# Batched matrix product of x and w by Strassen-Winograd recursion

A Trainium2 kernel in Tile, and a series of changes to it. Each change is traced through the code, then its result is given.

The difference of the cumulative sum is x itself, so the kernel computes x times w on 128 row tiles of 128 rows. Row tiles 0 to 2 are multiplied in bf16 while w streams into the eight W tiles, and their x parts rest in halves of W not yet fetched until the TensorEngine turns them into xP. Tile 3 is multiplied once w has been narrowed to f16 in place, and the remaining tiles run in groups of four: one Winograd level for g = 4, two levels from g = 8 on. The recursion keeps its weight differences in W and `inner`, its partial products in eight PSUM banks, and its results in four single-slot C tags that rotate from group to group. Data dependences traced in code order give the waits, and `after` adds a fixed issue order on the ACT, DVE and SP queues.

## The reference

~~~python
import numpy as np
def setup_inputs():
    B, S, D = 8, 2048, 2048
    return {
        "x": np.random.randn(B, S, D).astype(np.float32),
        "w": np.random.randn(D, D).astype(np.float32),
    }
def reference(x, w):
    cs = np.cumsum(x, axis=1)
    diff = cs - np.concatenate([np.zeros((cs.shape[0], 1, cs.shape[2]), dtype=np.float32), cs[:, :-1, :]], axis=1)
    return np.matmul(diff, w).astype(np.float32)
import numpy as _np_drawn
_drawn = setup_inputs
def setup_inputs():
    _np_drawn.random.seed(236103818)
    return _drawn()
~~~

## The kernel

This version passes the check below.

~~~python
from contextlib import ExitStack
import concourse.bass as bass
import concourse.tile as tile
from concourse import bass_isa, bass_utils, mybir
from concourse._compat import with_exitstack
from concourse.bass import ds, ts
@with_exitstack
def kernel_body(
    ctx: ExitStack,
    tc: tile.TileContext,
    x: bass.AP,
    w: bass.AP,
    out: bass.AP,
):
    nc = tc.nc
    P = 128
    B, S, D = x.shape
    M = B * S
    K = D
    N = D
    KO = K // P
    KH = KO // 2
    NH = N // 2
    NB = 512
    f16 = mybir.dt.float16
    bf16 = mybir.dt.bfloat16
    f32 = mybir.dt.float32
    ADD = mybir.AluOpType.add
    SUB = mybir.AluOpType.subtract
    MUL = mybir.AluOpType.mult
    MAX = mybir.AluOpType.max
    AX = mybir.AxisListType
    COPY = mybir.ActivationFunctionType.Copy
    ABS = mybir.ActivationFunctionType.Abs
    TOP = 2048.0
    ROW = 4000.0
    TINY = 1e-34
    EARLY = 3
    PLAIN = EARLY + 1
    KQ = KO // 4
    x2 = x.rearrange("b s d -> (b s) d")
    out2 = out.rearrange("b s d -> (b s) d")
    const = ctx.enter_context(tc.tile_pool(name="const", bufs=1))
    W = [const.tile([P, 4 * NH], f32, name=f"W{k}") for k in range(KH)]
    whole = [t.rearrange("p (a h n) -> p a h n", a=2, h=2) for t in W]
    pieces = [
        t.bitcast(f16).rearrange("p (i n j c) -> p i j n c", i=4, j=2, c=NB) for t in W
    ]
    B11, T1, B12, T2, B21, T3, B22, T4 = (
        [p[:, i // 2, i % 2] for p in pieces] for i in range(8)
    )
    wmax = const.tile([P, 2 * KO], f32, name="wmax")
    wred = const.tile([P, 1], f32, name="wred")
    uw = const.tile([P, 1], f32, name="uw")
    uinv = const.tile([P, 1], f32, name="uinv")
    fin = ctx.enter_context(tc.tile_pool(name="fin", bufs=2))
    small = ctx.enter_context(tc.tile_pool(name="small", bufs=6))
    xtpool = ctx.enter_context(tc.tile_pool(name="xT", bufs=2))
    psum = ctx.enter_context(tc.tile_pool(name="ps", bufs=1, space=bass.MemoryType.PSUM))
    def bank(i):
        return psum.tile([P, NB], f32, name=f"b{i}")
    def bring(t):
        xf = fin.tile([P, K], f32, name="fin")
        return xf, nc.sync.dma_start(xf, x2[ds(t * P, P), :])
    def measure(xf, waste):
        m = small.tile([P, 1], f32, name="m")
        return m, nc.scalar.activation(
            waste.bitcast(f16), xf, ABS, scale=1.0 / ROW, accum_out=m
        )
    def invert(m):
        s = small.tile([P, 1], f32, name="s")
        nc.vector.tensor_scalar(m, m, TINY, None, MAX)
        return s, nc.vector.reciprocal(s, m)
    def narrow(xf, s):
        xh = xf.bitcast(f16)[:, :K]
        return xh, nc.scalar.activation(xh, xf, COPY, scale=s)
    def place(t):
        if t % 2 == 0:
            return [xtpool.tile([P, KO, P], f16, name="xT")]
        return [xtpool.tile([P, KH, P], f16, name=f"xT{h}") for h in range(2)]
    def turn_over(xT, xh):
        n = K // len(xT)
        return [
            nc.sync.dma_start_transpose(a, xh[:, ds(i * n, n)])
            for i, a in enumerate(xT)
        ][-1]
    def prepare(t, waste, xf=None):
        if xf is None:
            xf, _ = bring(t)
        else:
            nc.sync.dma_start(xf, x2[ds(t * P, P), :])
        m, _ = measure(xf, waste)
        s, _ = invert(m)
        xh, _ = narrow(xf, s)
        xT = place(t)
        turn_over(xT, xh)
        return m, xT
    with tc.tile_pool(name="ring", bufs=7) as ring, tc.tile_pool(
        name="o", bufs=6
    ) as opool, tc.tile_pool(name="first", bufs=1) as first:
        eye = first.tile([P, P], bf16, name="eye")
        number = [first.tile([P, P], f32, name=f"number{i}") for i in range(3)]
        nc.vector.memset(number[0], 1.0)
        nc.vector.tensor_tensor_scan(
            number[1], number[0], number[0], 0.0, MUL, ADD
        )
        nc.vector.transpose(number[2], number[1])
        for i in range(0, P, 32):
            own = ds(i, 32)
            nc.vector.tensor_scalar(
                eye[own, :],
                number[1][own, :],
                number[2][own, i : i + 1],
                None,
                mybir.AluOpType.is_equal,
            )
        xP = first.tile([P, EARLY, KO, P], bf16, name="xP")
        def resting(q, r):
            return whole[KH - 1 - q][:, r // 2, 1, ds(r % 2 * NB, NB)]
        def load_x(q):
            for r in range(EARLY):
                nc.sync.dma_start(
                    resting(q, r), x2[ds(r * P, P), ds(q * KQ * P, KQ * P)]
                )
        def turn(t, xf, i):
            v = bank(6 + i % 2).bitcast(bf16)[:, :NB]
            xb = ring.tile([P, NB], bf16, name="xb", bufs=3)
            nc.vector.tensor_copy(xb, xf)
            for kk in range(KQ):
                at = ds(kk * P, P)
                nc.tensor.transpose(v[:, at], xb[:, at], eye)
            t = t.rearrange("p k m -> p (k m)")
            if i % 2 == 0:
                nc.scalar.copy(t, v)
            else:
                nc.vector.tensor_copy(t, v)
        def turn_x(q):
            for r in range(EARLY):
                turn(xP[:, r, ds(q * KQ, KQ), :], resting(q, r), q * EARLY + r)
        wb = {}
        def fetch(h, ko):
            wt = whole[ko % KH][:, ko // KH, h, :]
            nc.sync.dma_start(wt, w[ds(ko * P, P), ds(h * NH, NH)])
        def taken(h, ko):
            wt = whole[ko % KH][:, ko // KH, h, :]
            i = h * KO + ko
            b = wb[h, ko] = ring.tile([P, NH], bf16, name="wb")
            nc.scalar.copy(b, wt)
            engine = nc.vector
            engine.tensor_reduce(
                wmax[:, i : i + 1], wt, AX.X, MAX, apply_absolute_value=True
            )
        def plain(h, r, ko):
            for n in range(NH // NB):
                nc.tensor.matmul(
                    ps[r][n],
                    xP[:, r, ko, :],
                    wb[h, ko][:, ds(n * NB, NB)],
                    start=(ko == 0),
                    stop=(ko == KO - 1),
                )
        def put(c, rows, columns):
            nc.gpsimd.dma_start(out2[rows, columns], c)
        def plain_out(h, r):
            for n in range(2):
                if h == 0:
                    c = opool.tile([P, NB], f32, name="o")
                else:
                    c = ring.tile([P, NH], bf16, name="wb").bitcast(f32)
                if r % 2 == 0:
                    nc.scalar.copy(c, ps[r][n])
                else:
                    nc.vector.tensor_copy(c, ps[r][n])
                done.append((c, ds(r * P, P), ds(h * NH + n * NB, NB)))
        load_x(0)
        done = []
        for h in range(2):
            ps = [[bank(2 * r + n) for n in range(2)] for r in range(EARLY)]
            for ko in range(KO - KQ):
                if h == 0 and ko == KQ:
                    for q in range(1, 4):
                        load_x(q)
                fetch(h, ko)
                if h == 0 and ko == 0:
                    turn_x(0)
                if h == 0 and KQ <= ko < KQ + 3:
                    turn_x(ko - KQ + 1)
                taken(h, ko)
                for r in range(EARLY):
                    plain(h, r, ko)
            for ko in range(KO - KQ, KO):
                fetch(h, ko)
            if h == 1:
                late, _ = bring(EARLY)
            for ko in range(KO - KQ, KO):
                taken(h, ko)
            if h == 1:
                late_x = first.tile([P, KO, P], bf16, name="late")
                for q in range(4):
                    turn(late_x[:, ds(q * KQ, KQ), :], late[:, ds(q * NB, NB)], q)
                nc.vector.tensor_reduce(wred, wmax, AX.X, MAX)
                last = nc.gpsimd.partition_all_reduce(uw, wred, P, bass_isa.ReduceOp.max)
                nc.vector.tensor_scalar(uw, uw, TINY, 1.0 / TOP, MAX, MUL)
                nc.vector.reciprocal(uinv, uw)
                with tc.issue_after(last.ins):
                    for c, rows, columns in done:
                        put(c, rows, columns)
                done = []
            for r in range(EARLY):
                for ko in range(KO - KQ, KO):
                    plain(h, r, ko)
                plain_out(h, r)
        for c, rows, columns in done:
            put(c, rows, columns)
        def block(dst, a, h, k, engine):
            src = whole[k][:, a, h, :].rearrange("p (n c) -> p n c", c=NB)
            if engine is nc.vector:
                nc.vector.tensor_scalar(dst[k], src, uinv, None, MUL)
            else:
                nc.scalar.activation(dst[k], src, COPY, scale=uinv)
        def less(dst, p, q):
            for k in range(KH):
                nc.vector.tensor_tensor(dst[k], p[k], q[k], SUB)
        there = xP.rearrange("p r k m -> p (r k m)")
        waste = there[:, 2 * K :]
        got = {}
        got[PLAIN] = prepare(PLAIN, waste)
        for k in range(KH):
            block(B11, 0, 0, k, nc.vector if k % 2 else nc.scalar)
            block(B12, 0, 1, k, nc.vector)
        got[PLAIN + 1] = prepare(PLAIN + 1, waste, there[:, : 2 * K].bitcast(f32))
        for k in range(KH):
            block(B21, 1, 0, k, nc.vector)
        got[PLAIN + 2] = prepare(PLAIN + 2, waste)
        for k in range(KH):
            block(B22, 1, 1, k, nc.vector if k < 5 else nc.scalar)
        V, X = ([bank(i + n) for n in range(2)] for i in (6, 0))
        for a in range(2):
            for h in range(2):
                for k in range(KH):
                    for n in range(NH // NB):
                        nc.tensor.matmul(
                            (V, X)[h][n],
                            late_x[:, a * KH + k, :],
                            ((B11, B12), (B21, B22))[a][h][k][:, n, :],
                            start=(a == 0 and k == 0),
                            stop=(a == 1 and k == KH - 1),
                        )
        rows = ds(EARLY * P, P)
        for h in range(2):
            for n in range(2):
                c = opool.tile([P, NB], f32, name="o")
                nc.scalar.activation(c, (V, X)[h][n], COPY, scale=uw)
                put(c, rows, ds(h * NH + n * NB, NB))
        less(T1, B12, B11)
    class Part:
        def __init__(self, ap):
            self.all = ap
        def __getitem__(self, k):
            return self.all[:, k // 4, ds(k % 4 * P, P)]
        def half(self, n):
            return Quarter(self.all[:, n, :])
    class Quarter:
        def __init__(self, ap):
            self.all = ap
        def __getitem__(self, k):
            return self.all[:, ds(k * P, P)]
    S1, S2, S4g, S4h, S0 = (Part(B12[j]) for j in range(5))
    inpool = ctx.enter_context(tc.tile_pool(name="inner", bufs=1))
    inner = inpool.tile([P, 30, NB], f16, name="inner")
    spare = [inner[:, j, :] for j in range(30)]
    spare += [B12[k][:, n, :] for k in range(5, KH) for n in range(2)]
    def quarters(b):
        return *([spare.pop() for _ in range(4)] for _ in range(3)), *(
            [t[:, n, :] for t in b[4 * a : 4 * a + 4]] for a in range(2) for n in range(2)
        )
    in2, in3, in4 = quarters(B21), quarters(B22), quarters(T4)
    cpool = ctx.enter_context(tc.tile_pool(name="C", bufs=1))
    def product(ps, a, b, first):
        for k in range(KH):
            for n in range(NH // NB):
                nc.tensor.matmul(
                    ps[n],
                    a[k],
                    b[k][:, n, :],
                    start=(first and k == 0),
                    stop=(k == KH - 1),
                    skip_group_check=True,
                )
    def product_in(ps, a, b, first):
        for k in range(4):
            nc.tensor.matmul(
                ps, a[k], b[k], start=(first and k == 0), stop=(k == 3), skip_group_check=True
            )
    last = {}
    def after(engine, ask):
        if engine in last:
            with tc.issue_after(last[engine].ins):
                said = ask()
        else:
            said = ask()
        last[engine] = said[-1] if isinstance(said, tuple) else said
        return said
    def both(ps):
        return ps.unsqueeze(1).to_broadcast([P, 2, NB])
    def halves(c):
        return c.rearrange("p (n c) -> p n c", c=NB)
    def pieces_of(dst, ps):
        if isinstance(ps, list):
            return [(dst[:, ds(n * NB, NB)], ps[n]) for n in range(2)]
        return [(dst, ps)]
    def keep(dst, ps, scale):
        for c, p in pieces_of(dst, ps):
            after("act", lambda: nc.scalar.activation(c, p, COPY, scale=scale))
    def add(dst, ps, scale):
        for c, p in pieces_of(dst, ps):
            after(
                "dve", lambda: nc.vector.scalar_tensor_tensor(c, p, scale, c, MUL, ADD)
            )
    def put(c, t, h):
        after(
            "sp", lambda: nc.sync.dma_start(out2[ds(t * P, P), ds(h * NH, NH)], c)
        )
    def total(dst, p, q, op):
        after("dve", lambda: nc.vector.tensor_tensor(dst.all, p.all, q.all, op))
    def less(dst, p, q):
        for k in range(len(dst)):
            after("dve", lambda: nc.vector.tensor_tensor(dst[k], p[k], q[k], SUB))
    def less_in(Q1, Q2, Q4, t11, t12, t21, t22):
        less(Q1, t12, t11)
        less(Q2, t22, Q1)
        less(Q4, t21, Q2)
    def less_in3(Q1, Q2, Q4, t11, t12, t21, t22):
        less(t12, t22, t12)
    def new_c(slot):
        return cpool.tile([P, NH], f32, name=f"c{slot}")
    END = M // P
    came = {}
    units = {}
    def fetch_x(t):
        if t < END:
            came[t], _ = after("sp", lambda: bring(t))
    def weigh(t, slot):
        if t < END:
            xf = came.pop(t)
            m, _ = after("act", lambda: measure(xf, new_c(slot)))
            got[t] = m, None, xf
    def weigh_in(t, ps):
        if t < END:
            xf = came.pop(t)
            m = small.tile([P, 1], f32, name="m")
            m4 = small.tile([P, 4], f32, name="m4")
            for i in range(4):
                at = ds(i * NB, NB)
                after(
                    "act",
                    lambda: nc.scalar.activation(
                        ps[i % 2],
                        xf[:, at],
                        ABS,
                        scale=1.0 / ROW,
                        accum_out=m4[:, i : i + 1],
                    ),
                )
            after("dve", lambda: nc.vector.tensor_reduce(m, m4, AX.X, ADD))
            got[t] = m, None, xf
    def scale_of(t):
        if t < END:
            m, _, xf = got[t]
            s, _ = after("dve", lambda: invert(m))
            came[t] = xf, s
    def ready(t):
        if t < END:
            if t not in came:
                scale_of(t)
            xf, s = came[t]
            xh, _ = after("act", lambda: narrow(xf, s))
            came[t] = xh
    def turn(t):
        if t < END:
            xT, xh = place(t), came[t]
            got[t] = got[t][0], xT
            after("sp", lambda: turn_over(xT, xh))
    def unit(t):
        u = small.tile([P, 1], f32, name="u")
        after("dve", lambda: nc.vector.tensor_scalar(u, got[t][0], uw, None, MUL))
        return u
    def parts(t):
        xT = got[t][1]
        if len(xT) == 1:
            xT = xT[0][:, :KH, :], xT[0][:, KH:, :]
        return [Part(a.rearrange("p (n k) m -> p n (k m)", n=2)) for a in xT]
    def sums_in(a, b, first, second):
        a11, a12, a21, a22 = a.half(0), a.half(1), b.half(0), b.half(1)
        s1, s2, s3, s4 = (p.half(n) for p in (first, second) for n in range(2))
        def half_one():
            total(s1, a21, a22, ADD)
            total(s2, s1, a11, SUB)
        def half_two():
            total(s3, a11, a21, SUB)
            total(s4, a12, s2, SUB)
        return half_one, half_two, (a11, a12, a22, s1, s2, s3, s4)
    def inner_product(A, Q, banks, Cg, Ch, ug, uh, between=None):
        a11, a12, a22, s1, s2, s3, s4 = A
        Q1, Q2, Q4, t11, Q3, t21, t22 = Q
        q, e, y, z = banks
        product_in(q, a11, t11, True)
        add(Cg[:, :NB], q, ug)
        product_in(y, a12, t21, True)
        add(Cg[:, :NB], y, ug)
        if between:
            between(0)
        product_in(e, s1, Q1, True)
        product_in(q, s2, Q2, False)
        add(Cg[:, NB:], q, ug)
        if between:
            between(1)
        product_in(z, s4, t22, True)
        add(Cg[:, NB:], z, ug)
        add(Cg[:, NB:], e, ug)
        product_in(y, a22, Q4, True)
        add(Ch[:, :NB], y, uh)
        add(Ch[:, NB:], e, uh)
        if between:
            between(2)
        product_in(q, s3, Q3, False)
        add(halves(Ch), both(q), uh)
    def sums(t0, S4=None):
        A11, A12 = parts(t0)
        A21, A22 = parts(t0 + 1)
        total(S1, A21, A22, ADD)
        total(S2, S1, A11, SUB)
        total(A21, A11, A21, SUB)
        if S4:
            total(S4, A12, S2, SUB)
        return A21
    def group_plain(g, X, Y, Z, V, a, b, c, d):
        h = g + 2
        ug, uh = unit(g), unit(h)
        A11g, A12g = parts(g)
        A11h, A12h = parts(h)
        A21g, A22g = parts(g + 1)
        product(X, A11g, B11, True)
        C11g = new_c(a)
        keep(C11g, X, ug)
        product(V, A12g, B21, True)
        less(T2, B22, T1)
        less(T3[:2], B22[:2], B12[:2])
        total(S1, A21g, A22g, ADD)
        total(S2, S1, A11g, SUB)
        product(Y, A11h, B11, True)
        C11h = new_c(b)
        keep(C11h, Y, uh)
        weigh(h + 1, d)
        scale_of(h + 1)
        add(C11g, V, ug)
        total(A21g, A11g, A21g, SUB)
        put(C11g, g, 0)
        ready(h + 1)
        turn(h + 1)
        fetch_x(h + 4)
        less(T3[2:], B22[2:], B12[2:])
        product(Z, A12h, B21, True)
        add(C11h, Z, uh)
        put(C11h, h, 0)
        vg, vh = unit(g + 1), unit(h + 1)
        total(S4g, A12g, S2, SUB)
        less(T4, B21, T2)
        product(X, S2, T2, False)
        C12g = new_c(c)
        keep(C12g, X, ug)
        weigh(g + 4, d)
        scale_of(g + 4)
        product(Z, S1, T1, True)
        C22 = new_c(d)
        keep(C22, Z, vg)
        ready(g + 4)
        turn(g + 4)
        fetch_x(g + 5)
        product(X, A21g, T3, False)
        add(C22, X, vg)
        put(C22, g + 1, 1)
        A22h = parts(h + 1)[1]
        S3h = sums(h, S4h)
        product(Z, S4g, B22, False)
        add(C12g, Z, ug)
        put(C12g, g, 1)
        product(X, A22g, T4, False)
        C21 = new_c(b)
        keep(C21, X, vg)
        put(C21, g + 1, 0)
        weigh(h + 4, a)
        scale_of(h + 4)
        product(Y, S2, T2, False)
        C12h = new_c(a)
        keep(C12h, Y, uh)
        ready(h + 4)
        turn(h + 4)
        fetch_x(h + 5)
        less_in(*in2)
        less_in3(*in2)
        product(Z, S1, T1, True)
        C22 = new_c(d)
        keep(C22, Z, vh)
        weigh(g + 5, b)
        scale_of(g + 5)
        product(Y, S3h, T3, False)
        add(C22, Y, vh)
        put(C22, h + 1, 1)
        ready(g + 5)
        turn(g + 5)
        product(Z, S4h, B22, False)
        add(C12h, Z, uh)
        put(C12h, h, 1)
        fetch_x(g + 8)
        less_in(*in3)
        product(Y, A22h, T4, False)
        C21 = new_c(c)
        keep(C21, Y, vh)
        put(C21, h + 1, 0)
    def group(g, X, Y, Z, V, a, b, c, d):
        h = g + 2
        second = g == PLAIN + 4
        A11g, A12g = parts(g)
        A11h, A12h = parts(h)
        A21g, A22g = parts(g + 1)
        banks = V + Z
        q, e, y, z = banks
        if second:
            product(X, A11g, B11, True)
            units[g], units[h] = unit(g), unit(h)
        u = ug, uh = units.pop(g), units.pop(h)
        C11g = new_c(a)
        keep(C11g, X, ug)
        S3g = sums(g, S4g)
        if second:
            weigh(h + 1, c)
            ready(h + 1)
            less_in(*in4)
        turn(h + 1)
        fetch_x(h + 4)
        product(Y, A11h, B11, True)
        C11h = new_c(b)
        keep(C11h, Y, uh)
        weigh_in(g + 4, V)
        scale_of(g + 4)
        vg, vh = unit(g + 1), unit(h + 1)
        A21h, A22h = parts(h + 1)
        product(X, S2, T2, False)
        C12g = new_c(c)
        keep(C12g, X, ug)
        one, two, A2 = sums_in(A12g, A12h, S4h, S0)
        one()
        two()
        product(Z, S1, T1, True)
        C22 = new_c(d)
        keep(C22, Z, vg)
        add(C12g, Z, ug)
        total(S1, A21h, A22h, ADD)
        total(A21h, A11h, A21h, SUB)
        total(S2, S1, A11h, SUB)
        S3h = A21h
        product(X, S3g, T3, False)
        add(C22, X, vg)
        put(C22, g + 1, 1)
        ready(g + 4)
        def between_2(i):
            if i == 0:
                turn(g + 4)
            if i == 1:
                weigh(h + 4, d)
            if i == 2:
                put(C11g, g, 0)
                fetch_x(g + 5)
                ready(h + 4)
        inner_product(A2, in2, banks, C11g, C11h, *u, between_2)
        if second:
            less_in3(*in3)
            less_in3(*in4)
        total(S4h, A12h, S2, SUB)
        turn(h + 4)
        put(C11h, h, 0)
        fetch_x(h + 5)
        one, two, A3 = sums_in(S4g, S4h, S0, S3g)
        one()
        two()
        product(Y, S2, T2, False)
        C12h = new_c(d)
        keep(C12h, Y, uh)
        product(Z, S1, T1, True)
        C22 = new_c(a)
        keep(C22, Z, vh)
        add(C12h, Z, uh)
        weigh(g + 5, b)
        one, two, A4 = sums_in(A22g, A22h, S1, S2)
        def between_3(i):
            if i == 2:
                put(C12g, g, 1)
                scale_of(g + 5)
                ready(g + 5)
        def seven():
            product(Y, S3h, T3, False)
            add(C22, Y, vh)
            put(C22, h + 1, 1)
        def four():
            a11, a12, a22, s1, s2, s3, s4 = A4
            Q1, Q2, Q4, t11, Q3, t21, t22 = in4
            C21g, C21h = new_c(b), new_c(c)
            product_in(X[0], a12, t21, False)
            product_in(q, a11, t11, True)
            product_in(X[1], s4, t22, False)
            keep(C21g, X, vg)
            turn(g + 5)
            fetch_x(g + 8)
            add(C21g[:, :NB], q, vg)
            product_in(e, s1, Q1, True)
            add(C21g[:, NB:], e, vg)
            product_in(Y[0], a22, Q4, False)
            keep(C21h, Y, vh)
            product_in(q, s2, Q2, False)
            add(C21g[:, NB:], q, vg)
            put(C21g, g + 1, 0)
            weigh(h + 5, d)
            if g + 4 < END:
                product(X, parts(g + 4)[0], B11, True)
            add(C21h[:, NB:], e, vh)
            product_in(q, s3, Q3, False)
            scale_of(h + 5)
            for t in (g + 4, h + 4) if g + 4 < END else ():
                units[t] = unit(t)
            add(halves(C21h), both(q), vh)
            put(C21h, h + 1, 0)
            ready(h + 5)
        def four_last():
            a11, a12, a22, s1, s2, s3, s4 = A4
            Q1, Q2, Q4, t11, Q3, t21, t22 = in4
            C21g, C21h = new_c(b), new_c(c)
            product_in(q, a11, t11, True)
            keep(C21g[:, :NB], q, vg)
            product_in(X[0], a12, t21, False)
            add(C21g[:, :NB], X[0], vg)
            product_in(X[1], s4, t22, False)
            keep(C21g[:, NB:], X[1], vg)
            product_in(e, s1, Q1, True)
            add(C21g[:, NB:], e, vg)
            keep(C21h[:, NB:], Y[1], vh)
            add(C21h[:, NB:], e, vh)
            product_in(q, s2, Q2, False)
            add(C21g[:, NB:], q, vg)
            put(C21g, g + 1, 0)
            product_in(Y[0], a22, Q4, False)
            keep(C21h[:, :NB], Y[0], vh)
            product_in(q, s3, Q3, False)
            for n in range(2):
                at = ds(n * NB, NB)
                add(C21h[:, at], q, vh)
                nc.scalar.dma_start(out2[ds((h + 1) * P, P), at], C21h[:, at])
        inner_product(A3, in3, banks, C12g, C12h, *u, between_3)
        put(C12h, h, 1)
        one()
        two()
        seven()
        (four if g + 4 < END else four_last)()
    fetch_x(PLAIN + 3)
    fetch_x(PLAIN + 4)
    banks = [bank(i) for i in range(8)]
    banks = [banks[i : i + 2] for i in range(0, 8, 2)]
    slots = 0, 1, 2, 3
    for g in range(PLAIN, END, 4):
        (group_plain if g == PLAIN else group)(g, *banks, *slots)
        a, b, c, d = slots
        slots = (b, d, a, c) if g == PLAIN else (a, d, b, c)
_INS = ['x', 'w']
_OUTS = [((8, 2048, 2048), 'float32')]
def kernel(**inputs):
    import numpy as _np
    import concourse.bacc as _bacc
    import concourse.tile as _tile
    from concourse import mybir as _mybir
    from concourse.bass_utils import run_bass_kernel_spmd as _run
    nc = _bacc.Bacc("TRN2", target_bir_lowering=False, num_devices=1)
    arrays, args = {}, []
    for name in _INS:
        a = _np.ascontiguousarray(inputs[name])
        if a.dtype.kind in "iu":
            a = a.astype(_np.int64)
        arrays[f"in_{name}_dram"] = a
        args.append(nc.dram_tensor(f"in_{name}_dram", a.shape, _mybir.dt.from_np(a.dtype), kind="ExternalInput").ap())
    for i, (shape, dtype) in enumerate(_OUTS):
        dt = _mybir.dt.from_np(_np.dtype(dtype))
        args.append(nc.dram_tensor(f"out_{i}_dram", shape, dt, kind="ExternalOutput").ap())
    with _tile.TileContext(nc) as tc:
        kernel_body(tc, *args)
    r = _run(nc, [arrays], core_ids=[0])
    got = tuple(r.results[0][f"out_{i}_dram"] for i in range(len(_OUTS)))
    return got[0]
~~~

## The check

Each version is built for the chip and then run in the instruction-level simulator with its race detector on. The run must end, and the outputs must be finite and agree with the reference within bounds. A version can fail by a data race (a PSUM bank conflict among them), a semaphore race, a deadlock, NaN or inf, wrong values, a read of memory that it has not written, or a refusal by the build. The simulator fills memory that was never written with NaN and refuses most reads of bytes that still belong to an earlier tile. Tile gives a tile its slot at its first write; tiles of one tag take their slots in the order in which the code first writes them, while other ready work may be reordered; a deadlock over slots is found when the kernel is built.

## Change 1, to the kernel above

This one passes the check and is taken as given; some later changes start from it.

~~~diff
--- before.py
+++ after.py
@@ -605,7 +605,7 @@
         def four():
             a11, a12, a22, s1, s2, s3, s4 = A4
             Q1, Q2, Q4, t11, Q3, t21, t22 = in4
-            C21g, C21h = new_c(b), new_c(c)
+            C21g, C21h = new_c(b), new_c(c if g + 4 < END else a)
             product_in(X[0], a12, t21, False)
             product_in(q, a11, t11, True)
             product_in(X[1], s4, t22, False)
~~~

## Change 2, on top of change 1

~~~diff
--- before.py
+++ after.py
@@ -181,13 +181,13 @@
                     for q in range(1, 4):
                         load_x(q)
                 fetch(h, ko)
-                if h == 0 and ko == 0:
+                if h == 0 and ko % KQ == 0 and ko == 0:
                     turn_x(0)
-                if h == 0 and KQ <= ko < KQ + 3:
-                    turn_x(ko - KQ + 1)
                 taken(h, ko)
                 for r in range(EARLY):
                     plain(h, r, ko)
+                if h == 0 and ko % KQ == 2:
+                    turn_x(ko // KQ + 1)
             for ko in range(KO - KQ, KO):
                 fetch(h, ko)
             if h == 1:
@@ -605,7 +605,7 @@
         def four():
             a11, a12, a22, s1, s2, s3, s4 = A4
             Q1, Q2, Q4, t11, Q3, t21, t22 = in4
-            C21g, C21h = new_c(b), new_c(c if g + 4 < END else a)
+            C21g, C21h = new_c(b), new_c(c)
             product_in(X[0], a12, t21, False)
             product_in(q, a11, t11, True)
             product_in(X[1], s4, t22, False)
@@ -631,36 +631,20 @@
             add(halves(C21h), both(q), vh)
             put(C21h, h + 1, 0)
             ready(h + 5)
-        def four_last():
-            a11, a12, a22, s1, s2, s3, s4 = A4
-            Q1, Q2, Q4, t11, Q3, t21, t22 = in4
-            C21g, C21h = new_c(b), new_c(c)
-            product_in(q, a11, t11, True)
-            keep(C21g[:, :NB], q, vg)
-            product_in(X[0], a12, t21, False)
-            add(C21g[:, :NB], X[0], vg)
-            product_in(X[1], s4, t22, False)
-            keep(C21g[:, NB:], X[1], vg)
-            product_in(e, s1, Q1, True)
-            add(C21g[:, NB:], e, vg)
-            keep(C21h[:, NB:], Y[1], vh)
-            add(C21h[:, NB:], e, vh)
-            product_in(q, s2, Q2, False)
-            add(C21g[:, NB:], q, vg)
-            put(C21g, g + 1, 0)
-            product_in(Y[0], a22, Q4, False)
-            keep(C21h[:, :NB], Y[0], vh)
-            product_in(q, s3, Q3, False)
-            for n in range(2):
-                at = ds(n * NB, NB)
-                add(C21h[:, at], q, vh)
-                nc.scalar.dma_start(out2[ds((h + 1) * P, P), at], C21h[:, at])
-        inner_product(A3, in3, banks, C12g, C12h, *u, between_3)
-        put(C12h, h, 1)
-        one()
-        two()
-        seven()
-        (four if g + 4 < END else four_last)()
+        if g + 4 < END:
+            inner_product(A3, in3, banks, C12g, C12h, *u, between_3)
+            put(C12h, h, 1)
+            one()
+            two()
+            seven()
+            four()
+        else:
+            one()
+            two()
+            seven()
+            four()
+            inner_product(A3, in3, Z + V, C12g, C12h, *u, between_3)
+            put(C12h, h, 1)
     fetch_x(PLAIN + 3)
     fetch_x(PLAIN + 4)
     banks = [bank(i) for i in range(8)]
~~~

The change issues turn_x(1) to turn_x(3) after plain at ko % KQ == 2, gives C21h slot c again, and has the last group run four before inner_product on in3. Two things are to be checked: whether load_x(q) has filled resting(q, r) before turn_x(q) reads it, and whether C12g has had its last access in slot c before C21h is first written there.

`load_x(q)` for q = 1 to 3 still runs at `ko == KQ`, that is ko = 4, while `turn_x(ko // KQ + 1)` now runs at ko = 2, 6 and 10. At ko = 2 it is turn_x(1), which reads resting(1, r) in W[6]; only W[0] to W[2] and W[7] have been written by then. That is a read of unwritten memory, but it shows only when instructions are run. Slots are given out earlier, during the build.

The last group is g = 124, where the rotation gives a, b, c, d = 1, 0, 2, 3, so c is the single slot of `c2`. `keep(C12g, X, ug)` takes it, and its last access is `put(C12g, g, 1)` in between_3, now traced after four. Inside four, `keep(C21h, Y, vh)` needs the same slot.

The circle closes as follows. The store of C12g waits for inner_product's adds into C12g. The "dve" chain puts those behind `add(C21h[:, NB:], e, vh)`. That add waits for the keep of C21h, the keep waits for `c2`, and `c2` waits for the store.

Verdict: it deadlocks.

Result: the version deadlocked.

~~~text
DeadlockException: Deadlock detected!
Tile c2_11664 (needed by I-11689, InstActivation from kernel.py::314) is waiting for a slot of tag 'c2' (without tag= or offset=, a tile's tag is its name) of pool 'C' (bufs=1); all of that tag's slots are held by c2_11507.
If the tiles on a line above must be live at the same time, raise bufs= for their tag or give some of them another tag.
  line 676, in kernel: with _tile.TileContext(nc) as tc:
~~~

## Change 3, on top of change 1

~~~diff
--- before.py
+++ after.py
@@ -181,13 +181,13 @@
                     for q in range(1, 4):
                         load_x(q)
                 fetch(h, ko)
-                if h == 0 and ko == 0:
+                if h == 0 and ko % KQ == 0 and ko == 0:
                     turn_x(0)
-                if h == 0 and KQ <= ko < KQ + 3:
-                    turn_x(ko - KQ + 1)
                 taken(h, ko)
                 for r in range(EARLY):
                     plain(h, r, ko)
+                if h == 0 and ko % KQ == 2:
+                    turn_x(ko // KQ + 1)
             for ko in range(KO - KQ, KO):
                 fetch(h, ko)
             if h == 1:
@@ -631,36 +631,20 @@
             add(halves(C21h), both(q), vh)
             put(C21h, h + 1, 0)
             ready(h + 5)
-        def four_last():
-            a11, a12, a22, s1, s2, s3, s4 = A4
-            Q1, Q2, Q4, t11, Q3, t21, t22 = in4
-            C21g, C21h = new_c(b), new_c(c)
-            product_in(q, a11, t11, True)
-            keep(C21g[:, :NB], q, vg)
-            product_in(X[0], a12, t21, False)
-            add(C21g[:, :NB], X[0], vg)
-            product_in(X[1], s4, t22, False)
-            keep(C21g[:, NB:], X[1], vg)
-            product_in(e, s1, Q1, True)
-            add(C21g[:, NB:], e, vg)
-            keep(C21h[:, NB:], Y[1], vh)
-            add(C21h[:, NB:], e, vh)
-            product_in(q, s2, Q2, False)
-            add(C21g[:, NB:], q, vg)
-            put(C21g, g + 1, 0)
-            product_in(Y[0], a22, Q4, False)
-            keep(C21h[:, :NB], Y[0], vh)
-            product_in(q, s3, Q3, False)
-            for n in range(2):
-                at = ds(n * NB, NB)
-                add(C21h[:, at], q, vh)
-                nc.scalar.dma_start(out2[ds((h + 1) * P, P), at], C21h[:, at])
-        inner_product(A3, in3, banks, C12g, C12h, *u, between_3)
-        put(C12h, h, 1)
-        one()
-        two()
-        seven()
-        (four if g + 4 < END else four_last)()
+        if g + 4 < END:
+            inner_product(A3, in3, banks, C12g, C12h, *u, between_3)
+            put(C12h, h, 1)
+            one()
+            two()
+            seven()
+            four()
+        else:
+            one()
+            two()
+            seven()
+            four()
+            inner_product(A3, in3, Z + V, C12g, C12h, *u, between_3)
+            put(C12h, h, 1)
     fetch_x(PLAIN + 3)
     fetch_x(PLAIN + 4)
     banks = [bank(i) for i in range(8)]
~~~

The change issues turn_x(1) to turn_x(3) after plain at ko % KQ == 2, and has the last group run four, with C21h in slot a, before inner_product on in3 with banks Z + V. Two things are to be checked: whether C22 has left slot a before C21h is first written, and whether load_x(q) has filled resting(q, r) before turn_x(q) reads it.

In the last group C22 is written with `keep(C22, Z, vh)` in slot a, finished by `add(C22, Y, vh)` and stored by `put(C22, h + 1, 1)`, both inside seven. The else branch calls seven before four, and C21h is first written there by `keep(C21h, Y, vh)`. None of C22's accesses waits for C21h, so slot a changes hands cleanly, while C12g stays alone in slot c until between_3 stores it. The slots hold.

load_x(0) runs before the loop, and load_x(1) to load_x(3) run at `ko == KQ`, ko = 4. turn_x now runs at ko = 2, 6 and 10 for quarters 1, 2 and 3. Quarters 2 and 3 are read after ko = 4, but turn_x(1) comes two trips before its load.

resting(1, r) is the h = 1 half of W[6]. Up to ko = 2 the writers of W are load_x(0), into W[7], and fetch(0, 0) to fetch(0, 2), into W[0] to W[2]. The tensor_copy in turn therefore reads W[6] unwritten. turn_x(1) is not repeated, so xP blocks 4 to 7 would also stay wrong on a chip.

Verdict: it reads memory that it has not written, or goes out of bounds.

Result: the version read memory that it had not written, or went out of bounds.

~~~text
RuntimeError: Attempt to read data for sbuf tensor W6_64 (id: 12) accessed memory that's uninitialized
~~~

## Change 4, to the kernel above

~~~diff
--- before.py
+++ after.py
@@ -177,17 +177,16 @@
         for h in range(2):
             ps = [[bank(2 * r + n) for n in range(2)] for r in range(EARLY)]
             for ko in range(KO - KQ):
-                if h == 0 and ko == KQ:
-                    for q in range(1, 4):
-                        load_x(q)
+                if h == 0 and ko % KQ == 2:
+                    load_x(ko // KQ + 1)
                 fetch(h, ko)
-                if h == 0 and ko == 0:
+                if h == 0 and ko % KQ == 0 and ko == 0:
                     turn_x(0)
-                if h == 0 and KQ <= ko < KQ + 3:
-                    turn_x(ko - KQ + 1)
                 taken(h, ko)
                 for r in range(EARLY):
                     plain(h, r, ko)
+                if h == 0 and ko % KQ == 2:
+                    turn_x(ko // KQ + 1)
             for ko in range(KO - KQ, KO):
                 fetch(h, ko)
             if h == 1:
@@ -536,7 +535,9 @@
         if second:
             weigh(h + 1, c)
             ready(h + 1)
+            less_in3(*in3)
             less_in(*in4)
+            less_in3(*in4)
         turn(h + 1)
         fetch_x(h + 4)
         product(Y, A11h, B11, True)
@@ -574,9 +575,6 @@
                 fetch_x(g + 5)
                 ready(h + 4)
         inner_product(A2, in2, banks, C11g, C11h, *u, between_2)
-        if second:
-            less_in3(*in3)
-            less_in3(*in4)
         total(S4h, A12h, S2, SUB)
         turn(h + 4)
         put(C11h, h, 0)
@@ -598,69 +596,41 @@
                 put(C12g, g, 1)
                 scale_of(g + 5)
                 ready(g + 5)
-        def seven():
-            product(Y, S3h, T3, False)
-            add(C22, Y, vh)
-            put(C22, h + 1, 1)
-        def four():
-            a11, a12, a22, s1, s2, s3, s4 = A4
-            Q1, Q2, Q4, t11, Q3, t21, t22 = in4
-            C21g, C21h = new_c(b), new_c(c)
-            product_in(X[0], a12, t21, False)
-            product_in(q, a11, t11, True)
-            product_in(X[1], s4, t22, False)
-            keep(C21g, X, vg)
-            turn(g + 5)
-            fetch_x(g + 8)
-            add(C21g[:, :NB], q, vg)
-            product_in(e, s1, Q1, True)
-            add(C21g[:, NB:], e, vg)
-            product_in(Y[0], a22, Q4, False)
-            keep(C21h, Y, vh)
-            product_in(q, s2, Q2, False)
-            add(C21g[:, NB:], q, vg)
-            put(C21g, g + 1, 0)
-            weigh(h + 5, d)
-            if g + 4 < END:
-                product(X, parts(g + 4)[0], B11, True)
-            add(C21h[:, NB:], e, vh)
-            product_in(q, s3, Q3, False)
-            scale_of(h + 5)
-            for t in (g + 4, h + 4) if g + 4 < END else ():
-                units[t] = unit(t)
-            add(halves(C21h), both(q), vh)
-            put(C21h, h + 1, 0)
-            ready(h + 5)
-        def four_last():
-            a11, a12, a22, s1, s2, s3, s4 = A4
-            Q1, Q2, Q4, t11, Q3, t21, t22 = in4
-            C21g, C21h = new_c(b), new_c(c)
-            product_in(q, a11, t11, True)
-            keep(C21g[:, :NB], q, vg)
-            product_in(X[0], a12, t21, False)
-            add(C21g[:, :NB], X[0], vg)
-            product_in(X[1], s4, t22, False)
-            keep(C21g[:, NB:], X[1], vg)
-            product_in(e, s1, Q1, True)
-            add(C21g[:, NB:], e, vg)
-            keep(C21h[:, NB:], Y[1], vh)
-            add(C21h[:, NB:], e, vh)
-            product_in(q, s2, Q2, False)
-            add(C21g[:, NB:], q, vg)
-            put(C21g, g + 1, 0)
-            product_in(Y[0], a22, Q4, False)
-            keep(C21h[:, :NB], Y[0], vh)
-            product_in(q, s3, Q3, False)
-            for n in range(2):
-                at = ds(n * NB, NB)
-                add(C21h[:, at], q, vh)
-                nc.scalar.dma_start(out2[ds((h + 1) * P, P), at], C21h[:, at])
         inner_product(A3, in3, banks, C12g, C12h, *u, between_3)
         put(C12h, h, 1)
         one()
         two()
-        seven()
-        (four if g + 4 < END else four_last)()
+        product(Y, S3h, T3, False)
+        add(C22, Y, vh)
+        put(C22, h + 1, 1)
+        a11, a12, a22, s1, s2, s3, s4 = A4
+        Q1, Q2, Q4, t11, Q3, t21, t22 = in4
+        C21g, C21h = new_c(b), new_c(c)
+        product_in(X[0], a12, t21, False)
+        product_in(q, a11, t11, True)
+        product_in(X[1], s4, t22, False)
+        keep(C21g, X, vg)
+        turn(g + 5)
+        fetch_x(g + 8)
+        add(C21g[:, :NB], q, vg)
+        product_in(e, s1, Q1, True)
+        add(C21g[:, NB:], e, vg)
+        product_in(Y[0], a22, Q4, False)
+        keep(C21h, Y, vh)
+        product_in(q, s2, Q2, False)
+        add(C21g[:, NB:], q, vg)
+        put(C21g, g + 1, 0)
+        weigh(h + 5, d)
+        if g + 4 < END:
+            product(X, parts(g + 4)[0], B11, True)
+        add(C21h[:, NB:], e, vh)
+        product_in(q, s3, Q3, False)
+        scale_of(h + 5)
+        for t in (g + 4, h + 4) if g + 4 < END else ():
+            units[t] = unit(t)
+        add(halves(C21h), both(q), vh)
+        put(C21h, h + 1, 0)
+        ready(h + 5)
     fetch_x(PLAIN + 3)
     fetch_x(PLAIN + 4)
     banks = [bank(i) for i in range(8)]
~~~

The change issues load_x and turn_x one quarter at a time at ko % KQ == 2, moves both less_in3 calls to the top of group, and runs the body of four inline for every group. Two things are to be checked: whether each quarter of xP is loaded and turned before plain reads it, and whether the inlined body gives right sums and free slots in the last group.

At ko = 2, 6 and 10 the loop calls load_x for q = 1, 2 and 3 before fetch, and turn_x of the same q after plain. plain first reads quarter q at ko = 4, 8 and 12, so each quarter is turned two trips ahead. The resting pieces are h = 1 halves of W[6], W[5] and W[4]; fetch writes only h = 0 halves during this pass, and the h = 1 fetches come after the reads in code order and wait for them.

less_in3 now runs once on in3 and once on in4, at g = 8. less_in(*in3) ran in group_plain and less_in(*in4) stands between the two calls, so both read the original t12, and Q3 is t22 - t12 when A3 and A4 are multiplied.

In the last group, g = 124, C21g takes slot b after `put(C11h, h, 0)`, and C21h takes slot c after between_3 has stored C12g. In the inlined body turn, fetch_x, weigh, scale_of and ready receive tiles of 129 or more and do nothing at END = 128; the B11 product and the units loop are guarded by `g + 4 < END`. The inlined lines are those of seven and four, which every earlier group from g = 8 on already ran.

Verdict: it passes the check.

Result: the version passed the check.

## Change 5, on top of change 1

~~~diff
--- before.py
+++ after.py
@@ -631,36 +631,20 @@
             add(halves(C21h), both(q), vh)
             put(C21h, h + 1, 0)
             ready(h + 5)
-        def four_last():
-            a11, a12, a22, s1, s2, s3, s4 = A4
-            Q1, Q2, Q4, t11, Q3, t21, t22 = in4
-            C21g, C21h = new_c(b), new_c(c)
-            product_in(q, a11, t11, True)
-            keep(C21g[:, :NB], q, vg)
-            product_in(X[0], a12, t21, False)
-            add(C21g[:, :NB], X[0], vg)
-            product_in(X[1], s4, t22, False)
-            keep(C21g[:, NB:], X[1], vg)
-            product_in(e, s1, Q1, True)
-            add(C21g[:, NB:], e, vg)
-            keep(C21h[:, NB:], Y[1], vh)
-            add(C21h[:, NB:], e, vh)
-            product_in(q, s2, Q2, False)
-            add(C21g[:, NB:], q, vg)
-            put(C21g, g + 1, 0)
-            product_in(Y[0], a22, Q4, False)
-            keep(C21h[:, :NB], Y[0], vh)
-            product_in(q, s3, Q3, False)
-            for n in range(2):
-                at = ds(n * NB, NB)
-                add(C21h[:, at], q, vh)
-                nc.scalar.dma_start(out2[ds((h + 1) * P, P), at], C21h[:, at])
-        inner_product(A3, in3, banks, C12g, C12h, *u, between_3)
-        put(C12h, h, 1)
-        one()
-        two()
-        seven()
-        (four if g + 4 < END else four_last)()
+        if g + 4 < END:
+            inner_product(A3, in3, banks, C12g, C12h, *u, between_3)
+            put(C12h, h, 1)
+            one()
+            two()
+            seven()
+            four()
+        else:
+            one()
+            two()
+            seven()
+            four()
+            inner_product(A3, in3, Z + V, C12g, C12h, *u, between_3)
+            put(C12h, h, 1)
     fetch_x(PLAIN + 3)
     fetch_x(PLAIN + 4)
     banks = [bank(i) for i in range(8)]
~~~

The change removes four_last and has the last group run one, two, seven and four before inner_product on in3, which takes banks Z + V. Two things are to be checked: whether C21h in slot a and C12g in slot c can each be written and stored in that order, and whether the operands of A3 and the banks in Z + V are intact and free when inner_product uses them.

In the last group, g = 124, the slots a, b, c, d are 1, 0, 2, 3. C22 leaves slot a with `put(C22, h + 1, 1)` in seven, and four, called next, first writes C21h there. C21g takes slot b, which C11h left with `put(C11h, h, 0)`. C12g and C12h keep c and d; four's `weigh(h + 5, d)` does nothing, since h + 5 = 131 is past END = 128. No access in four waits for C12g, so the stores in between_3 and after inner_product close no circle.

A3 lies in S4g, S4h, S0 and S3g. one and two write S1 and S2 and read A22g and A22h, and seven reads S3h, so A3 stays intact; in3 has no writer after g = 8.

With Z + V, q and e are Z, last read by `keep(C22, Z, vh)` and `add(C12h, Z, uh)`; y and z are V, already read by four's adds. The first product into each has start set. The Trainium skill's PSUM page states that such a matmul clears the written-bits of its own bank only, so each sum begins fresh.

Verdict: it passes the check.

Result: the version passed the check.

## Change 6, on top of change 5

~~~diff
--- before.py
+++ after.py
@@ -177,14 +177,11 @@
         for h in range(2):
             ps = [[bank(2 * r + n) for n in range(2)] for r in range(EARLY)]
             for ko in range(KO - KQ):
-                if h == 0 and ko == KQ:
-                    for q in range(1, 4):
-                        load_x(q)
+                if h == 0 and ko % KQ == 2:
+                    load_x(ko // KQ + 1)
                 fetch(h, ko)
-                if h == 0 and ko == 0:
+                if h == 0 and ko % KQ == 0 and ko == 0:
                     turn_x(0)
-                if h == 0 and KQ <= ko < KQ + 3:
-                    turn_x(ko - KQ + 1)
                 taken(h, ko)
                 for r in range(EARLY):
                     plain(h, r, ko)
~~~

The change issues load_x one quarter at a time at ko % KQ == 2 and removes the turn_x calls at KQ <= ko < KQ + 3, keeping turn_x(0). Two things are to be checked: whether the resting pieces written by load_x stay clear of the weights that fetch brings into W, and whether every quarter of xP is written before plain reads it.

resting(q, r) is `whole[KH - 1 - q][:, r // 2, 1, ...]`, so load_x(1), load_x(2) and load_x(3) at ko = 2, 6 and 10 write h = 1 halves of W[6], W[5] and W[4]. During this pass fetch(0, ko) writes only h = 0 halves, which are other columns of the same tiles. The fetches of the h = 1 pass overwrite the resting pieces later, ordered by the dependence on the earlier write. The pieces stay clear of the weights.

Until the last plain call, xP is written in one place only, the copies at the end of turn called from turn_x; its later use as scratch through `there` comes after. The diff removes the calls for quarters 1 to 3 and leaves turn_x(0) at ko = 0, which writes xP blocks 0 to 3 for r = 0, 1 and 2. Of the 48 blocks of xP, 36 have no writer before plain reads them; the data loaded for them stays in W until it is overwritten.

plain takes `xP[:, r, ko, :]` as its stationary operand. For ko = 0 to 3 that is written. At ko = 4, r = 0, the matmul reads block 4 of xP, which holds nothing that the kernel has written, and the first read of unwritten memory is there.

Verdict: it reads memory that it has not written, or goes out of bounds.

Result: the version read memory that it had not written, or went out of bounds.

~~~text
RuntimeError: Attempt to read data for sbuf tensor xP_102 (id: 22) accessed memory that's uninitialized
~~~

## Change 7, to the kernel above

~~~diff
--- before.py
+++ after.py
@@ -536,7 +536,9 @@
         if second:
             weigh(h + 1, c)
             ready(h + 1)
+            less_in3(*in3)
             less_in(*in4)
+            less_in3(*in4)
         turn(h + 1)
         fetch_x(h + 4)
         product(Y, A11h, B11, True)
@@ -574,9 +576,6 @@
                 fetch_x(g + 5)
                 ready(h + 4)
         inner_product(A2, in2, banks, C11g, C11h, *u, between_2)
-        if second:
-            less_in3(*in3)
-            less_in3(*in4)
         total(S4h, A12h, S2, SUB)
         turn(h + 4)
         put(C11h, h, 0)
@@ -659,8 +658,37 @@
         put(C12h, h, 1)
         one()
         two()
-        seven()
-        (four if g + 4 < END else four_last)()
+        product(Y, S3h, T3, False)
+        add(C22, Y, vh)
+        put(C22, h + 1, 1)
+        a11, a12, a22, s1, s2, s3, s4 = A4
+        Q1, Q2, Q4, t11, Q3, t21, t22 = in4
+        C21g, C21h = new_c(b), new_c(c)
+        product_in(X[0], a12, t21, False)
+        product_in(q, a11, t11, True)
+        product_in(X[1], s4, t22, False)
+        keep(C21g, X, vg)
+        turn(g + 5)
+        fetch_x(g + 8)
+        add(C21g[:, :NB], q, vg)
+        product_in(e, s1, Q1, True)
+        add(C21g[:, NB:], e, vg)
+        product_in(Y[0], a22, Q4, False)
+        keep(C21h, Y, vh)
+        product_in(q, s2, Q2, False)
+        add(C21g[:, NB:], q, vg)
+        put(C21g, g + 1, 0)
+        weigh(h + 5, d)
+        if g + 4 < END:
+            product(X, parts(g + 4)[0], B11, True)
+        add(C21h[:, NB:], e, vh)
+        product_in(q, s3, Q3, False)
+        scale_of(h + 5)
+        for t in (g + 4, h + 4) if g + 4 < END else ():
+            units[t] = unit(t)
+        add(halves(C21h), both(q), vh)
+        put(C21h, h + 1, 0)
+        ready(h + 5)
     fetch_x(PLAIN + 3)
     fetch_x(PLAIN + 4)
     banks = [bank(i) for i in range(8)]
~~~

The change moves less_in3 on in3 and in4 to the top of group and replaces the calls of seven, four and four_last with the body of seven and four inline. Two things are to be checked: whether less_in has read the original t12 of in3 and in4 before less_in3 overwrites it, and whether the inlined body is right for the last group in slots, banks and guarded calls.

less_in(*in3) stands in group_plain, before the group g = 8 begins. In the top block of g = 8 the order is less_in3 on in3, less_in on in4, less_in3 on in4, all in the "dve" chain. Each less_in therefore reads the original t12, and the removal of the later pair leaves one in-place step per list: t12 becomes t22 - t12 once. The whole B22 and T4 are last multiplied in group_plain, and the overwrites wait for those reads.

The inlined body follows inner_product on A3 in every group. For g = 124, C12g has been stored in between_3 when C21h first takes slot c, and C11h has been stored before C21g takes slot b.

X and Y carry on with start unset, so `product_in(X[0], a12, t21, False)` adds to the sums there; q and e restart in V. The Trainium skill's PSUM page states that a start matmul clears only its own bank, so X and Y keep their bits. Calls on tiles of 129 and up return at `if t < END`, and the B11 product and units loop test `g + 4 < END`.

Verdict: it passes the check.

Result: the version passed the check.

## Change 8, on top of change 7

~~~diff
--- before.py
+++ after.py
@@ -177,17 +177,16 @@
         for h in range(2):
             ps = [[bank(2 * r + n) for n in range(2)] for r in range(EARLY)]
             for ko in range(KO - KQ):
-                if h == 0 and ko == KQ:
-                    for q in range(1, 4):
-                        load_x(q)
+                if h == 0 and ko % KQ == 2:
+                    load_x(ko // KQ + 1)
                 fetch(h, ko)
-                if h == 0 and ko == 0:
+                if h == 0 and ko % KQ == 0 and ko == 0:
                     turn_x(0)
-                if h == 0 and KQ <= ko < KQ + 3:
-                    turn_x(ko - KQ + 1)
                 taken(h, ko)
                 for r in range(EARLY):
                     plain(h, r, ko)
+                if h == 0 and ko % KQ == 2:
+                    turn_x(ko // KQ + 1)
             for ko in range(KO - KQ, KO):
                 fetch(h, ko)
             if h == 1:
~~~

The change issues load_x(ko // KQ + 1) before fetch, and turn_x of the same quarter after plain, at ko % KQ == 2 of the first half. Two things are to be checked: whether each quarter of xP is written before the first plain that reads it, and whether the resting pieces in W are loaded before turn_x reads them and stay clear of fetch until then.

plain reads `xP[:, r, ko, :]`, so quarter 1 is first needed at ko = 4, quarter 2 at ko = 8 and quarter 3 at ko = 12, the last in the loops that follow the range of 12. turn_x(1), turn_x(2) and turn_x(3) stand after plain at ko = 2, 6 and 10. Each quarter is thus written two trips before its first reader, and turn_x(0) still runs at ko = 0, since `ko % KQ == 0 and ko == 0` is true there alone. The turns use banks 6 and 7, while plain accumulates in banks 0 to 5.

load_x of the same q stands at the top of the same trip, so resting(q, r) has a writer ahead of the tensor_copy in turn, which waits for that DMA. The pieces lie in the h = 1 halves of W[6], W[5] and W[4]. fetch(0, ko) writes h = 0 halves only. The first fetch onto a resting piece of these three is fetch(1, 4), in W[4]; it belongs to the h = 1 pass and waits for the reads of turn_x(3), which precede it in code order.

Verdict: it passes the check.

Result: the version passed the check.
